# A change to a kernel

A Trainium2 kernel in raw Bass. Each change is traced through the code before it is run; then its result is given, and at the end why.

## The inputs

From the reference program:

~~~python
D_MODEL = 2048
BATCH = 1
SEQ = 256
DEPTH = 2
CHUNK = 64
Q_BLOCK = 128
MLA_HEADS = 8
Q_LORA = 512
KV_LORA = 256
NOPE_DIM = 128
ROPE_DIM = 64
QK_HEAD = NOPE_DIM + ROPE_DIM
MLA_V_DIM = 128
MLA_WIDTH = MLA_HEADS * MLA_V_DIM
ROPE_BASE = 10000.0
GLA_HEADS = 4
GLA_DK = 128
GLA_DV = 256
GLA_K_WIDTH = GLA_HEADS * GLA_DK
GLA_WIDTH = GLA_HEADS * GLA_DV
GATE_RANK = 16
GATE_TAU = 16.0
MIX_WIDTH = MLA_WIDTH + GLA_WIDTH
IN_SPLITS = (Q_LORA, KV_LORA, ROPE_DIM, GLA_K_WIDTH, GLA_K_WIDTH, GLA_WIDTH, GATE_RANK, GLA_WIDTH)
IN_DIM = sum(IN_SPLITS)
D_FF = 5632
CONV_W = 3
NORM_EPS = 1e-6
kernel_name = "hybrid_mla_gla_convffn_trunk"
_drawn_inputs = setup_inputs
def setup_inputs(seed: int = 0) -> dict:
    key = jax.random.key(seed)
    ks = jax.random.split(key, 24)
    L = DEPTH
    def nrm(k, shape, fan_in):
        return jax.random.normal(k, shape, jnp.float32) * (fan_in ** -0.5)
    def gain(k, shape):
        return 1.0 + 0.02 * jax.random.normal(k, shape, jnp.float32)
    x = jax.random.normal(ks[0], (BATCH, SEQ, D_MODEL), jnp.float32)
    positions = jnp.broadcast_to(jnp.arange(SEQ, dtype=jnp.int32), (BATCH, SEQ))
    return {
        "x": x,
        "positions": positions,
        "attn_norm": gain(ks[1], (L, D_MODEL)),
        "w_in": nrm(ks[2], (L, D_MODEL, IN_DIM), D_MODEL),
        "cq_norm": gain(ks[3], (L, Q_LORA)),
        "w_uq": nrm(ks[4], (L, Q_LORA, MLA_HEADS * QK_HEAD), Q_LORA),
        "ckv_norm": gain(ks[5], (L, KV_LORA)),
        "w_ukv": nrm(ks[6], (L, KV_LORA, MLA_HEADS * (NOPE_DIM + MLA_V_DIM)), KV_LORA),
        "q_norm": gain(ks[7], (L, QK_HEAD)),
        "k_norm": gain(ks[8], (L, QK_HEAD)),
        "w_gate": nrm(ks[9], (L, GATE_RANK, GLA_K_WIDTH), GATE_RANK),
        "b_gate": 0.1 * jax.random.normal(ks[10], (L, GLA_K_WIDTH), jnp.float32),
        "gla_out_norm": gain(ks[11], (L, GLA_DV)),
        "mla_out_norm": gain(ks[12], (L, MLA_WIDTH)),
        "w_out": nrm(ks[13], (L, MIX_WIDTH, D_MODEL), MIX_WIDTH),
        "ffn_norm": gain(ks[14], (L, D_MODEL)),
        "w_up": nrm(ks[15], (L, D_MODEL, 2 * D_FF), D_MODEL),
        "conv_w": nrm(ks[16], (L, CONV_W, 2 * D_FF), CONV_W),
        "conv_b": 0.02 * jax.random.normal(ks[17], (L, 2 * D_FF), jnp.float32),
        "w_down": nrm(ks[18], (L, D_FF, D_MODEL), D_FF),
    }
def setup_inputs(seed=0):
    import zlib
    import numpy as np
    out = dict(_drawn_inputs(seed))
    spreads = {}
    factors = {'cq_norm': 4.569,
     'q_norm': 4.064,
     'k_norm': 4.696,
     'gla_out_norm': 5.676,
     'mla_out_norm': 3.046,
     'ffn_norm': 3.231,
     'conv_b': 3.091}
    for name, (base, spread) in spreads.items():
        noise = np.random.default_rng([zlib.crc32(name.encode()), seed]).standard_normal(out[name].shape)
        drawn = base * np.exp(spread * noise) if base else spread * noise
        out[name] = __import__('jax').numpy.asarray(drawn.astype(out[name].dtype))
    for name, factor in factors.items():
        out[name] = (out[name] * factor).astype(out[name].dtype)
    return out
~~~

## The kernel

This version passes the check below. Parts that the changes do not touch are left out, as marked.

~~~python
from contextlib import ExitStack
import numpy as np
import concourse.bass as bass
from concourse import mybir
F32 = mybir.dt.float32
F32R = mybir.dt.float32r
I32 = mybir.dt.int32
ACT = mybir.ActivationFunctionType
ALU = mybir.AluOpType
AX_X = mybir.AxisListType.X
P = 128
T = 256
TT = T // P
D = 2048
KT = D // P
DEPTH = 2
EPS = 1e-6
NEG = -1e30
Q_LORA, KV_LORA, ROPE, NOPE, VD, HEADS = 512, 256, 64, 128, 128, 8
QK = NOPE + ROPE
GH, GDK, GDV, RANK, TAU, CHUNK = 4, 128, 256, 16, 16.0, 64
GK_W, GV_W = GH * GDK, GH * GDV
C_CQ, C_CKV = 0, Q_LORA
C_KR = C_CKV + KV_LORA
C_GQ = C_KR + ROPE
C_GK = C_GQ + GK_W
C_GV = C_GK + GK_W
C_A = C_GV + GV_W
C_G = C_A + RANK
D_FF = 5632
FT = D_FF // P
GROUP = 4
NG = FT // GROUP
CONV = 3
SLOTS = 3
WORDS = 2048
K_TOK = [0, 6, 10]
K_MISC = 4
K_FEAT = K_TOK[2] + 4
K_UKV = K_FEAT + 18
K_UQ = K_UKV + HEADS // 4
K_OUT = K_UQ + HEADS // 2
K_FFN = K_OUT + 16
GROUP_CHUNKS = 12
CHUNKS = K_FFN + NG * GROUP_CHUNKS
ROUNDS = CHUNKS // SLOTS
U_TOK = 0
U_FEAT = U_TOK + 3
U_UKV = U_FEAT + 9
U_UQ = U_UKV + 6
U_OUT = U_UQ + HEADS
U_FFN = U_OUT + 16
GROUP_UNITS = 12
UNITS = U_FFN + NG * GROUP_UNITS
PAIRS = UNITS // 2
assert CHUNKS % SLOTS == 0 and UNITS % 2 == 0 and K_FFN % SLOTS == 0 and U_FFN % 2 == 0
FEAT_COLS = [C_GQ, C_GQ + 256, C_CQ, C_CQ + 256, C_CKV, C_G, C_G + 256, C_G + 512, C_G + 768]
Z_GQ, Z_CQ, Z_CKV, Z_G = 0, 4, 8, 10
H_FEAT, H_UKV, H_UQ, H_FFN = 0, 9, 13, 21
HALF_COPIES = H_FFN + NG * 4
MID_UNITS = 8 + NG * 4
ROW_LOADS = DEPTH * 16
TWO_PI = 6.283185307179586
TURN_PARTS = (6.28125, 0.0019350051879882812, 3.01991598196686e-07)
NEARLY_PI = 3.1415925
ROUNDER = 12582912.0
ROPE_BASE = 10000.0
G_ATTN, G_FFN, G_CQ, G_CKV, G_MLA, G_GLA, G_QN, G_QR, G_KN, G_KR = 0, 16, 32, 36, 38, 46, 48, 49, 50, 51
GAINS = 52
FT2 = 2 * FT
PARAMS = GAINS + (CONV + 1) * FT2
CO_ID, CO_ONES, CO_SEL, CO_SUF, CO_ROT, CO_IND, CO_FREQ, CO_EPS, CO_EPSQ = 0, 128, 256, 512, 640, 768, 770, 771, 772
CONSTS = 773
class Signal:
    def __init__(self, sem, n):
        self.sem, self.n = sem, n
    def at(self, turn, count):
        return turn * self.n + count
def trunk_program(nc, t, out):
    with ExitStack() as ctx:
        def sb(name, shape, dt=F32):
            return ctx.enter_context(nc.sbuf_tensor(name, shape, dt))
        def semaphore(name):
            return ctx.enter_context(nc.semaphore(name))
        def signal(name, n):
            return Signal(semaphore(name), n)
# ... lines 87 to 89 left out
        xT = sb("xT", [P, KT, T])
# ... lines 91 to 101 left out
        params_all = sb("params_all", [P, DEPTH, PARAMS])
# ... lines 103 to 108 left out
        xtok = [z[:, 0:8, :].rearrange("p a b -> p (a b)"), qkn[:, 0:8, :].rearrange("p a b -> p (a b)")]
        rows = gv[:, :, :].rearrange("p a b -> p (a b)")
# ... lines 111 to 131 left out
        ident = cst[:, CO_ID:CO_ID + P]
# ... lines 133 to 148 left out
        G = ctx.enter_context(nc.psum_tensor("G", [P, 4, 512], F32))
        X = ctx.enter_context(nc.psum_tensor("X", [P, 4, 512], F32))
        def h_slot(which, tile):
            return (tile + 8 * which) % KT
        def turn_of(j):
            return (j + 4) % 8
        def normed_at(j):
            order = [4, 5, 6, 0, 7, 1, 2, 3]
            return sum(3 if i >= 4 else 1 for i in order[:order.index(j) + 1])
        def gain(col):
            return gains[:, col:col + 1]
        def bank2(u):
            if u >= U_FFN and (u - U_FFN) % 4 >= 2:
                return X[:, 2 * (u % 2):2 * (u % 2) + 2, :]
            return G[:, 2 * (u % 2):2 * (u % 2) + 2, :]
        def head_parts(buf, k):
            rows = buf[:, k % SLOTS, 0:4 * 2 * QK].rearrange("p (a c) -> p a c", a=4)
            as_loaded = rows.rearrange("p a (h c) -> p a h c", h=2)
# ... lines 167 to 169 left out
        raw_landed = [semaphore(f"raw_landed{s}") for s in range(SLOTS)]
        hi_ready = semaphore("hi_ready")
        lo_ready = semaphore("lo_ready")
        slot_free = semaphore("slot_free")
        unit_done = semaphore("unit_done")
        unit_free = semaphore("unit_free")
        half_copied = semaphore("half_copied")
        const_landed = semaphore("const_landed")
        rows_landed = semaphore("rows_landed")
        at_column_0 = semaphore("at_column_0")
        x_landed = semaphore("x_landed")
        zeroed = semaphore("zeroed")
        rows_turned = semaphore("rows_turned")
        rows_copied = semaphore("rows_copied")
        x_turned = semaphore("x_turned")
        x_copied = semaphore("x_copied")
        out_turned = semaphore("out_turned")
        out_copied = semaphore("out_copied")
        out_stored = semaphore("out_stored")
        params_set = signal("params_set", 1)
        gate_landed = signal("gate_landed", 32)
        misc_landed = [signal(f"misc_landed{i}", 16) for i in range(2)]
        in_squared = signal("in_squared", 8)
        in_square_used = signal("in_square_used", 6)
# ... lines 194 to 262 left out
        x_added = semaphore("x_added")
        pads_zeroed = signal("pads_zeroed", 2)
        X_ADDS = U_FFN - U_OUT + NG * 8
# ... lines 266 to 275 left out
        w_in = t["w_in"].rearrange("l (k p) n -> l p k n", p=P)
# ... lines 277 to 281 left out
        TURN_ROUNDS, TURN_PAIRS = 2 * GROUP_CHUNKS // SLOTS, GROUP_UNITS
        def mlp_order(e, l, up, down):
            r0, p0 = l * ROUNDS, l * PAIRS
            up(l, 0, 0, r0, K_FFN, p0, U_FFN)
            with e.Fori(0, (NG - 1) // 2) as j:
                r, p = r0 + j * TURN_ROUNDS, p0 + j * TURN_PAIRS
                up(l, 2 * j + 1, 1, r, K_FFN + 8, p, U_FFN + 4)
                down(l, 2 * j, 0, r, K_FFN + 16, p, U_FFN + 8)
                up(l, 2 * j + 2, 0, r, K_FFN + 20, p, U_FFN + 16)
                down(l, 2 * j + 1, 1, r, K_FFN + 28, p, U_FFN + 20)
            down(l, NG - 1, 0, r0, CHUNKS - 4, p0, UNITS - 8)
        block = ctx.enter_context(nc.Block())
        @block.sync
        def _(sp):
            def load(r, k, shape, src, at_start=False):
                n = shape[0] * shape[1]
                dst = raw[:, k % SLOTS, 0:n].rearrange("p (a b) -> p a b", a=shape[0])
                sp.wait_ge(lo_ready, r * SLOTS + k + 1)
                if at_start:
                    sp.sem_inc(at_column_0, 1)
                sp.dma_start(dst, src.rearrange("o p k n -> p (o k) n")).then_inc(raw_landed[k % SLOTS], 16)
            sp.dma_start(cst[:, :], t["consts"]).then_inc(const_landed, 16)
            for i in range(TT):
                sp.dma_start(xtok[i], t["x"][0, i * P:(i + 1) * P, :]).then_inc(x_landed, 16)
            def row(l, at, n, src):
                sp.dma_start(rows[at:at + n, l * P:(l + 1) * P], src).then_inc(rows_landed, 16)
            for l in range(DEPTH):
                row(l, G_ATTN, 16, t["attn_norm"][(l + 1) % DEPTH].rearrange("(a b) -> a b", b=P))
                row(l, G_FFN, 16, t["ffn_norm"][l].rearrange("(a b) -> a b", b=P))
                row(l, G_CQ, 4, t["cq_norm"][l].rearrange("(a b) -> a b", b=P))
                row(l, G_CKV, 2, t["ckv_norm"][l].rearrange("(a b) -> a b", b=P))
                row(l, G_MLA, 8, t["mla_out_norm"][l].rearrange("(a b) -> a b", b=P))
                row(l, G_GLA, 2, t["gla_out_norm"][l].rearrange("(a b) -> a b", b=P))
                for col, name in ((G_QN, "q_norm"), (G_KN, "k_norm")):
                    row(l, col, 1, t[name][l:l + 1, 0:NOPE])
                    for i in range(2):
                        sp.dma_start(rows[col + 1:col + 2, l * P + i * ROPE:l * P + (i + 1) * ROPE],
                                     t[name][l:l + 1, NOPE:QK]).then_inc(rows_landed, 16)
                for j in range(CONV + 1):
                    src = t["conv_w"][l, j] if j < CONV else t["conv_b"][l]
                    at = (DEPTH + l * (CONV + 1) + j) * P
                    sp.dma_start(rows[0:FT2, at:at + P], src.rearrange("(a b) -> a b", b=P)).then_inc(rows_landed, 16)
            def up(l, g, par, r, k, ur, u):
                for f in range(2):
                    for side in range(2):
                        for h in range(2):
                            load(r, k + 4 * f + 2 * side + h, (8, 256),
                                 w_up[bass.ds(l, 1), :, 8 * h:8 * h + 8,
                                      bass.ds(g * (GROUP * P) + (f * 256 + side * D_FF), 256)])
            def down(l, g, par, r, k, ur, u):
                for q in range(4):
                    load(r, k + q, (4, 512),
                         w_down[bass.ds(l, 1), :, bass.ds(g * GROUP, GROUP), 512 * q:512 * q + 512])
            with sp.Fori(0, DEPTH) as l:
                L, r = bass.ds(l, 1), l * ROUNDS
                def tokens_block(j):
                    for q in range(4):
                        c0 = C_GK + 512 * j
                        load(r, K_TOK[j] + q, (4, 512), w_in[L, :, 4 * q:4 * q + 4, c0:c0 + 512])
                tokens_block(0)
                for h in range(2):
                    k = K_MISC + h
                    dst = raw[:, k % SLOTS, 0:8 * 80].rearrange("p (a b) -> p a b", a=8)
                    sp.wait_ge(lo_ready, r * SLOTS + k + 1)
                    for a, b, c0 in ((0, ROPE, C_KR), (ROPE, ROPE + RANK, C_A)):
                        src = w_in[L, :, 8 * h:8 * h + 8, c0:c0 + b - a].rearrange("o p k n -> p (o k) n")
                        if a == 0:
                            sp.dma_start(dst[:, :, a:b], src).then_inc(raw_landed[k % SLOTS], 16)
                        else:
                            sp.dma_start(dst[:, :, a:b], src).then_inc(misc_landed[h].sem, 16)
                tokens_block(1)
                tokens_block(2)
# ... lines 354 to 359 left out
                    load(r, K_UQ + j, (4, 384), w_uq[L, :, :, 384 * j:384 * j + 384])
                for h in (1, 0):
                    for i in range(8):
                        load(r, K_OUT + 8 * (1 - h) + i, (8, 256), w_out[L, :, 8 * h:8 * h + 8, 256 * i:256 * i + 256],
                             i + h == 0)
                mlp_order(sp, l, up, down)
            for i in range(TT):
                sp.wait_ge(out_copied, 4 * (i + 1))
                sp.dma_start(out[0, i * P:(i + 1) * P, :], xtok[i]).then_inc(out_stored, 16)
            sp.wait_ge(out_stored, 16 * TT)
        @block.gpsimd
        def _(pool):
            def sum_squares(squared, used, turn):
                for i in range(1, 7):
                    pool.wait_ge(squared.sem, squared.at(turn, i + 1))
                    if i > 1:
                        pool.wait_ge(used.sem, used.at(turn, i - 1))
                    pool.tensor_tensor(sq_sum, sq[:, 0, :, :] if i == 1 else sq_sum, sq[:, i % 2, :, :],
                                       ALU.add).then_inc(used.sem, 1)
            sum_squares(in_squared, in_square_used, 0)
            with pool.Fori(0, DEPTH) as l:
                pool.wait_ge(params_set.sem, params_set.at(l, 1))
                pool.dma_start(wg[64:64 + RANK, :], t["w_gate"][bass.ds(l, 1)].rearrange("o a b -> (o a) b")).then_inc(gate_landed.sem, 16)
                pool.dma_start(wg[64 + RANK:64 + RANK + 1, :], t["b_gate"][bass.ds(l, 1)]).then_inc(gate_landed.sem, 16)
                pool.dma_start(cos[:, :].bitcast(I32), t["positions"].to_broadcast([P, T])).then_inc(positions_landed.sem, 16)
                def o_gate(h):
                    o = oT[:, :, h * T:(h + 1) * T]
                    pool.wait_ge(o_scaled.sem, o_scaled.at(l, 2 * h + 2))
                    pool.tensor_tensor(o, o, z[:, Z_G + 2 * h:Z_G + 2 * h + 2, :], ALU.mult).then_inc(o_gated.sem, 1)
                def o_round_off(h):
                    m = 8 + 2 * h
                    pool.wait_ge(o_high.sem, o_high.at(l, h + 1))
                    pool.tensor_tensor(hx[:, m:m + 2, T:2 * T], oT[:, :, h * T:(h + 1) * T],
                                       hx[:, m:m + 2, 0:T].bitcast(F32), ALU.subtract).then_inc(o_ready.sem, 1)
                pool.wait_ge(g_silu.sem, g_silu.at(l, 1))
                o_gate(0)
                for h in range(1, GH):
                    o_gate(h)
                    o_round_off(h - 1)
                o_round_off(GH - 1)
                for h in range(1, HEADS - 1):
                    pool.wait_ge(a_squared.sem, a_squared.at(l, h + 1))
                    if h > 1:
                        pool.wait_ge(a_square_used.sem, a_square_used.at(l, h - 1))
                    pool.tensor_tensor(a_sum, a_sq[:, 0, :] if h == 1 else a_sum, a_sq[:, h % 2, :],
                                       ALU.add).then_inc(a_square_used.sem, 1)
                sum_squares(ff_squared, ff_square_used, l)
                sum_squares(in_squared, in_square_used, l + 1)
        @block.scalar
        def _(act):
# ... lines 410 to 414 left out
            def split(r, k, l=None):
                n = WORDS
                if k in (K_MISC, K_MISC + 1):
                    n = 640
                    act.wait_ge(misc_landed[k - K_MISC].sem, misc_landed[k - K_MISC].at(l, 16))
                act.wait_ge(raw_landed[k % SLOTS], (r + k // SLOTS + 1) * 16)
                act.wait_ge(slot_free, r * SLOTS + k + 1)
                if K_UQ <= k < K_OUT:
                    for (_, part), (dst, _) in zip(head_parts(raw, k), head_parts(hi, k)):
                        ins = act.activation(dst, part, ACT.Copy)
                    ins.then_inc(hi_ready, 1)
                else:
                    act.activation(hi[:, k % SLOTS, 0:n], raw[:, k % SLOTS, 0:n], ACT.Copy).then_inc(hi_ready, 1)
            def copy_half(u, banks=2):
                act.activation(half[:, u % 2, 0:banks, :], bank2(u)[:, 0:banks, T:2 * T],
                               ACT.Copy).then_inc(half_copied, 1)
            def square_x(squared, used, turn, i):
                if i >= 2:
                    act.wait_ge(used.sem, used.at(turn, i - 1))
                act.activation(sq[:, i % 2, :, :], xT[:, 2 * i:2 * i + 2, :], ACT.Square).then_inc(squared.sem, 1)
            def norm_mean_root(l, which):
                act.wait_ge(norm_summed.sem, norm_summed.at(l, which + 1))
                act.activation(x_scale[:, :], X[:, which, 0:T], ACT.Sqrt, bias=eps, scale=1.0 / D).then_inc(norm_root.sem, 1)
                if which == 0:
                    act.activation(x_scale_rows, X[:, which, T:T + 2], ACT.Sqrt, bias=eps, scale=1.0 / D).then_inc(norm_root.sem, 1)
            def round_x(which, i, gain_at):
                for j in range(2):
                    tile = 2 * i + j
                    act.activation(hx[:, h_slot(which, tile), 0:T], xT[:, tile, :], ACT.Copy,
                                   scale=gain_at[:, tile:tile + 1]).then_inc(h_high.sem, 1)
            def mid_round(l, g, par, f):
                act.wait_ge(product_done.sem, product_done.at(l * NG + g, f + 1))
                m = GROUP * par + 2 * f
                act.activation(mid[:, m:m + 2, 0:T], yu, ACT.Copy).then_inc(mid_high.sem, 1)
            def up(l, g, par, r, k, ur, u):
                turn = l * NG + g
                for s in range(8):
# ... lines 452 to 460 left out
                    if s % 2:
                        act.wait_ge(slot_free, r * SLOTS + (k + s + 1 + SLOTS))
                        act.wait_ge(unit_free, ur * 2 + u + s // 2 + 1)
                        copy_half(u + s // 2)
                if k == K_FFN:
                    mid_round(l, g, par, 1)
            def down(l, g, par, r, k, ur, u):
                for q in range(4):
                    if k + q + 2 < CHUNKS:
                        split(r, k + q + 2)
                    if q == 1 and k + 4 < CHUNKS:
                        mid_round(l, g + 1, 1 - par, 1)
                    if k + 4 == CHUNKS:
                        for i in range(2 * q, 2 * q + 2):
                            act.wait_ge(unit_free, ur * 2 + u + i + 3)
                            square_x(in_squared, in_square_used, l + 1, i)
                            round_x(0, i, gains[:, G_ATTN:G_ATTN + KT])
            act.wait_ge(rows_copied, DEPTH)
            for i in range(8):
                act.wait_ge(x_copied, i + 1)
                square_x(in_squared, in_square_used, 0, i)
                round_x(0, i, params_all[:, DEPTH - 1, G_ATTN:G_ATTN + KT])
            with act.Fori(0, DEPTH) as l:
                r = l * ROUNDS
                def copy_uq(j):
                    act.wait_ge(unit_done, l * MID_UNITS + 4 + j + 1)
                    copy_half(U_UQ + 2 * j)
                    split(r, K_UQ + j + 2)
                    act.wait_ge(slot_free, r * SLOTS + K_UQ + j + 1 + SLOTS)
                    copy_half(U_UQ + 2 * j + 1, 1)
# ... lines 491 to 502 left out
                def o_round(h):
                    act.wait_ge(o_gated.sem, o_gated.at(l, h + 1))
                    act.activation(hx[:, 8 + 2 * h:10 + 2 * h, 0:T], oT[:, :, h * T:(h + 1) * T], ACT.Copy).then_inc(o_high.sem, 1)
                def qk_square(j):
                    u = U_UQ + 2 * j + 2 if j < 4 else U_UKV + (0, 1, 3, 4)[j - 4] + 1
                    act.wait_ge(unit_free, l * UNITS + u + 2)
                    if turn_of(j) >= 1:
                        act.wait_ge(qk_summed.sem, qk_summed.at(l, turn_of(j)))
                    heads = qn[:, 2 * j:2 * j + 2, :] if j < 4 else kn[:, 2 * j - 8:2 * j - 6, :]
                    act.activation(sq[:, 0, :, :], heads, ACT.Square).then_inc(qk_squared.sem, 1)
                    act.activation(sq[:, 1, 0, :], qkr[:, j, :], ACT.Square).then_inc(qk_squared.sem, 1)
                def qk_mean_root(j):
                    act.wait_ge(qk_summed.sem, qk_summed.at(l, turn_of(j) + 1))
                    act.activation(norms[:, 4 * j:4 * j + 4], X[:, j % 2, 0:4], ACT.Sqrt, bias=eps_q if j < 4 else eps,
                                   scale=1.0 if j < 4 else 1.0 / QK).then_inc(qk_root.sem, 1)
                split(r, 0)
                split(r, 1)
                for k in range(4):
                    split(r, k + 2, l)
                norm_mean_root(l, 0)
                for k in range(K_MISC, K_MISC + 2):
                    split(r, k + 2)
                act.wait_ge(slot_free, r * SLOTS + K_MISC + 2 + SLOTS)
                act.activation(rs[0:80, 0:T], X[0:80, 1, T:2 * T], ACT.Copy).then_inc(misc_half.sem, 1)
                for q in range(4):
                    split(r, K_TOK[1] + q + 2)
# ... lines 529 to 600 left out
                for h in range(HEADS):
# ... lines 602 to 613 left out
                    if h >= 2:
                        act.wait_ge(values_done.sem, values_done.at(l, h - 1))
                    act.activation(probT[:, h % 2, 0:3 * P], X[:, 2, 0:3 * P], ACT.Copy).then_inc(probs_copied.sem, 1)
                    if h >= 1:
                        a_square(l, h - 1)
# ... lines 619 to 621 left out
                for i in range(4):
                    act.wait_ge(a_scaled.sem, a_scaled.at(l, 2 * i + 2))
                    act.activation(hx[:, 2 * i:2 * i + 2, 0:T], qn[:, 2 * i:2 * i + 2, :], ACT.Copy).then_inc(a_high.sem, 1)
                for i in range(8):
                    split(r, K_OUT + 8 + i + 2)
                    act.wait_ge(unit_free, l * UNITS + U_OUT + 8 + i + 1 + 2)
                    square_x(ff_squared, ff_square_used, l, i)
                    if i < 4:
                        round_x(1, i, gains[:, G_FFN:G_FFN + KT])
                act.wait_ge(slot_free, r * SLOTS + K_FFN + SLOTS)
                for i in range(4, 8):
                    round_x(1, i, gains[:, G_FFN:G_FFN + KT])
                mlp_order(act, l, up, down)
        @block.vector
        def _(dve):
            def split(r, k):
                n = 640 if k in (K_MISC, K_MISC + 1) else WORDS
                s = k % SLOTS
                dve.wait_ge(hi_ready, r * SLOTS + k + 1)
                if K_UQ <= k < K_OUT:
                    for (_, part), (h, _), (dst, _) in zip(head_parts(raw, k), head_parts(hi, k), head_parts(lo, k)):
                        ins = dve.tensor_tensor(dst, part, h.bitcast(F32), ALU.subtract)
                    ins.then_inc(lo_ready, 1)
                else:
                    dve.tensor_tensor(lo[:, s, 0:n], raw[:, s, 0:n], hi[:, s, 0:n].bitcast(F32),
                                      ALU.subtract).then_inc(lo_ready, 1)
            def add_halves(u, dst, banks=2):
                dve.tensor_tensor(dst, bank2(u)[:, 0:banks, 0:T], half[:, u % 2, 0:banks, :],
                                  ALU.add).then_inc(unit_free, 1)
            def add_to_x(l, u, n, tile):
                two = xT[:, tile:tile + 2, :]
                dve.tensor_tensor(two, bank2(u)[:, :, 0:T], two, ALU.add).then_inc(x_added, 1)
                dve.wait_ge(x_added, l * X_ADDS + n + 1)
                dve.tensor_tensor(two, bank2(u)[:, :, T:2 * T], two, ALU.add).then_inc(unit_free, 1)
            def norm_scale_x(l, which):
                dve.wait_ge(norm_root.sem, norm_root.at(l, 2 + which))
# ... lines 658 to 660 left out
                dve.wait_ge(norm_scale.sem, norm_scale.at(l, 2 + which))
            def round_off_x(turn, which, i, gain_at):
                dve.wait_ge(h_high.sem, h_high.at(turn, 16 * which + 2 * i + 2))
                for j in range(2):
                    tile = 2 * i + j
                    h = hx[:, h_slot(which, tile), :]
                    dve.scalar_tensor_tensor(h[:, T:2 * T], xT[:, tile, :], gain_at[:, tile:tile + 1],
                                             h[:, 0:T].bitcast(F32), ALU.mult, ALU.subtract).then_inc(h_ready.sem, 1)
            def scaled(two):
                return two, two, x_scale[:, :].rearrange("p (o t) -> p o t", o=1).to_broadcast([P, 2, T]), ALU.mult
            def gated_product(l, g, f):
                turn = l * NG + g
                dve.wait_ge(conv_step.sem, conv_step.at(turn, 14 * f + 14))
                dve.wait_ge(gate_done.sem, gate_done.at(turn, f + 1))
                dve.tensor_tensor(yu, yg, yu, ALU.mult).then_inc(product_done.sem, 1)
            def mid_round_off(l, g, par, f):
                m = GROUP * par + 2 * f
                dve.wait_ge(mid_high.sem, mid_high.at(l * NG + g, f + 1))
                dve.tensor_tensor(mid[:, m:m + 2, T:2 * T], yu, mid[:, m:m + 2, 0:T].bitcast(F32),
                                  ALU.subtract).then_inc(mid_ready.sem, 1)
            def up(l, g, par, r, k, ur, u):
# ... lines 682 to 686 left out
                for s in range(8):
# ... lines 688 to 704 left out
                    add_halves(un, ub[:, :, CONV - 1:CONV - 1 + T])
                    dve.wait_ge(unit_free, ur * 2 + un + 3)
                    if s == 1:
                        dve.wait_ge(taps_set.sem, taps_set.at(turn, 1))
                    step = 14 * f + 7 * side
                    dve.tensor_tensor(*scaled(ub[:, :, CONV - 1:CONV - 1 + T])).then_inc(conv_step.sem, 1)
                    for n, j in enumerate((2, 1, 0)):
                        dve.wait_ge(conv_step.sem, conv_step.at(turn, step + 2 * n + 1))
# ... lines 713 to 720 left out
                                                         ALU.mult, ALU.add).then_inc(conv_step.sem, 1)
                if k == K_FFN:
                    gated_product(l, g, 1)
                    mid_round_off(l, g, par, 1)
            def down(l, g, par, r, k, ur, u):
                for q in range(4):
                    if k + q + 2 < CHUNKS:
                        split(r, k + q + 2)
                    if q == 0 and k + 4 < CHUNKS:
                        gated_product(l, g + 1, 1)
                    if q == 2 and k + 4 < CHUNKS:
                        mid_round_off(l, g + 1, 1 - par, 1)
                    for i in range(2):
                        if i == 0:
                            dve.wait_ge(unit_done, l * MID_UNITS + g * 4 + (8 + q + 1))
                        else:
                            dve.wait_ge(slot_free, r * SLOTS + (k + q + 1 + SLOTS))
                        add_to_x(l, u + 2 * q + i, g * 8 + (16 + 2 * q + i), 4 * q + 2 * i)
                    if k + 4 == CHUNKS and q >= 1:
                        round_off_x(l + 1, 0, 2 * q - 2, gains[:, G_ATTN:G_ATTN + KT])
                        round_off_x(l + 1, 0, 2 * q - 1, gains[:, G_ATTN:G_ATTN + KT])
                if k + 4 == CHUNKS:
                    round_off_x(l + 1, 0, 6, gains[:, G_ATTN:G_ATTN + KT])
                    round_off_x(l + 1, 0, 7, gains[:, G_ATTN:G_ATTN + KT])
            dve.sem_inc(lo_ready, SLOTS)
            dve.sem_inc(unit_free, 2)
            dve.memset(zm[64:96, :], 1.0).then_inc(zeroed, 1)
            dve.wait_ge(zeroed, 1)
            for l in range(DEPTH):
                dve.wait_ge(rows_turned, l + 1)
                dve.tensor_copy(params_all[:, l, :], G[:, l, 0:PARAMS]).then_inc(rows_copied, 1)
            dve.wait_ge(rows_copied, DEPTH)
            for s in range(8):
                dve.wait_ge(x_turned, s + 1)
                dve.tensor_copy(xT[:, 2 * s:2 * s + 2, :], X[:, s % 4, :].rearrange("p (a t) -> p a t", a=2)).then_inc(x_copied, 1)
                if s:
                    round_off_x(0, 0, s - 1, params_all[:, DEPTH - 1, G_ATTN:G_ATTN + KT])
            round_off_x(0, 0, 7, params_all[:, DEPTH - 1, G_ATTN:G_ATTN + KT])
            with dve.Fori(0, DEPTH) as l:
                r, ur = l * ROUNDS, l * PAIRS
                dve.wait_ge(h_ready.sem, h_ready.at(l, 16))
                dve.tensor_copy(gains[:, :], params_all[:, bass.ds(l, 1), 0:GAINS]
                                .rearrange("p o g -> p (o g)")).then_inc(params_set.sem, 1)
                dve.wait_ge(params_set.sem, params_set.at(l, 1))
                split(r, 0)
                split(r, 1)
                def tokens_out(j):
                    for q in range(4):
                        split(r, K_TOK[j] + q + 2)
                    dve.wait_ge(slot_free, r * SLOTS + K_TOK[j] + 4 + SLOTS)
                    if j == 0:
                        norm_scale_x(l, 0)
                    dst = gk if j == 0 else gv[:, :, 512 * (j - 1):512 * j]
                    for b in range(TT):
                        ins = dve.tensor_scalar(dst[:, b, :], bank2(U_TOK + j)[:, b, :], x_scale_rows[:, b:b + 1], None, ALU.mult)
                    ins.then_inc(unit_free, 1)
                def state_step(n):
                    dve.wait_ge(update_done.sem, update_done.at(l, n + 1))
# ... lines 779 to 793 left out
                def o_normed(h):
# ... lines 795 to 798 left out
                    for e in range(2):
                        o = oT[:, e, h * T:(h + 1) * T]
                        dve.scalar_tensor_tensor(o, o, gain(G_GLA + e), s, ALU.mult, ALU.mult).then_inc(o_scaled.sem, 1)
                tokens_out(0)
                for s in range(2):
# ... lines 804 to 807 left out
                dve.tensor_tensor(zm[0:80, :], zm[0:80, :], x_scale[0:80, :], ALU.mult).then_inc(misc_ready.sem, 1)
                dve.tensor_tensor(gain_qk, gain(G_QN), gain(G_KN), ALU.mult).then_inc(gains_joined.sem, 1)
                tokens_out(1)
                dve.wait_ge(gate_soft.sem, gate_soft.at(l, 3))
# ... lines 812 to 1005 left out
                for side in range(2):
                    dve.memset(ubuf[side][:, :, 0:CONV - 1], 0.0).then_inc(pads_zeroed.sem, 1)
                dve.wait_ge(pads_zeroed.sem, pads_zeroed.at(l, 2))
                for i in range(4, 8):
                    round_off_x(l, 1, i, gains[:, G_FFN:G_FFN + KT])
                mlp_order(dve, l, up, down)
                dve.wait_ge(unit_free, l * UNITS + UNITS + 2)
            for n in range(8):
                dve.wait_ge(out_turned, n + 1)
                dve.tensor_copy(xtok[n // 4][:, (n % 4) * 512:(n % 4 + 1) * 512], X[:, n % 4, :]).then_inc(out_copied, 1)
        @block.tensor
        def _(pe):
            def take(r, k):
                pe.wait_ge(lo_ready, r * SLOTS + (k + 1 + SLOTS))
                return hi[:, k % SLOTS, :], lo[:, k % SLOTS, :]
            def tile_pass(bank, w_hi, w_lo, x2, first, last):
                pe.matmul(bank, w_hi, x2, start=first, stop=False)
                return pe.matmul(bank[:, T:2 * T], w_lo, x2[:, 0:T], start=False, stop=last)
# ... lines 1024 to 1035 left out
            def bank_free(ur, u):
                pe.wait_ge(unit_free, ur * 2 + (u + 3 - (2 if u < U_FFN + 2 else 4)))
            def pair_chunk(r, k, u, slots, first, last, ready=None, ready_at=0):
                w_hi, w_lo = take(r, k)
                for i in range(2):
                    for a in range(8):
                        if ready is not None and i == 0 and a % 2 == 0:
                            pe.wait_ge(ready.sem, ready_at + (a + 2) // (1 if ready is h_ready else 2))
                        at = a * 256 + i * P
                        mm = tile_pass(bank2(u)[:, i, :], w_hi[:, at:at + P], w_lo[:, at:at + P],
                                       hx[:, slots + a, :], first and a == 0, last and a == 7)
                mm.then_inc(slot_free, 1)
# ... lines 1048 to 1059 left out
            def down(l, g, par, r, k, ur, u):
                pe.wait_ge(mid_ready.sem, mid_ready.at(l * NG + g, 2))
                for q in range(4):
                    w_hi, w_lo = take(r, k + q)
                    for i in range(4):
                        un = u + 2 * q + i // 2
                        if i % 2 == 0:
                            bank_free(ur, un)
                        for a in range(GROUP):
                            at = a * 512 + i * P
                            mm = tile_pass(bank2(un)[:, i % 2, :], w_hi[:, at:at + P], w_lo[:, at:at + P],
                                           mid[:, GROUP * par + a, :], a == 0, a == GROUP - 1)
                        if i == 1:
                            mm.then_inc(unit_done, 1)
                    mm.then_inc(slot_free, 1)
            pe.sem_inc(slot_free, SLOTS)
            pe.wait_ge(const_landed, 16)
            pe.wait_ge(rows_landed, ROW_LOADS * 16)
            for l in range(DEPTH):
                pe.transpose(G[:, l, 0:GAINS], rows[0:GAINS, l * P:(l + 1) * P], ident[0:GAINS, 0:GAINS])
                for j in range(CONV + 1):
                    at = (DEPTH + l * (CONV + 1) + j) * P
                    mm = pe.transpose(G[:, l, GAINS + j * FT2:GAINS + (j + 1) * FT2], rows[0:FT2, at:at + P],
                                      ident[0:FT2, 0:FT2])
                mm.then_inc(rows_turned, 1)
            pe.wait_ge(x_landed, 32)
            for s in range(8):
                if s >= 4:
                    pe.wait_ge(x_copied, s - 3)
                for j in range(2):
                    for i in range(TT):
                        mm = pe.transpose(X[:, s % 4, j * T + i * P:j * T + (i + 1) * P],
                                          xtok[i][:, (2 * s + j) * P:(2 * s + j + 1) * P], ident)
                mm.then_inc(x_turned, 1)
            pe.wait_ge(rows_copied, DEPTH)
            pe.wait_ge(x_copied, 8)
            with pe.Fori(0, DEPTH) as l:
                r, ur = l * ROUNDS, l * PAIRS
                def tokens_block(j):
                    bank_free(ur, U_TOK + j)
                    for q in range(4):
                        w_hi, w_lo = take(r, K_TOK[j] + q)
                        for a in range(4):
                            kt = 4 * q + a
                            if j == 0 and a % 2 == 0:
                                pe.wait_ge(h_ready.sem, h_ready.at(l, kt + 2))
                            for i in range(TT):
                                x_hi, x_lo = (hx[:, kt, b * T + i * P:b * T + (i + 1) * P] for b in range(2))
                                bank = bank2(U_TOK + j)[:, i, :]
                                pe.matmul(bank, x_hi, w_hi[:, 512 * a:512 * a + 512], start=kt == 0, stop=False)
                                pe.matmul(bank, x_lo, w_hi[:, 512 * a:512 * a + 512], start=False, stop=False)
                                mm = pe.matmul(bank, x_hi, w_lo[:, 512 * a:512 * a + 512], start=False, stop=kt == KT - 1)
                        mm.then_inc(slot_free, 1)
# ... lines 1113 to 1322 left out
                pe.matmul(X[:, 0, 0:T], ones, a_sq[:, 1, :], start=False, stop=True).then_inc(a_summed.sem, 1)
                out_g(7)
                for i in range(8):
                    bank_free(ur, U_OUT + 8 + i)
                    pair_chunk(r, K_OUT + 8 + i, U_OUT + 8 + i, 0, True, True, a_ready if i == 0 else None, a_ready.at(l, 0))
                mlp_order(pe, l, up, down)
            pe.wait_ge(unit_free, UNITS * DEPTH + 2)
            for n in range(8):
                if n >= 4:
                    pe.wait_ge(out_copied, n - 3)
                for i in range(4):
                    mm = pe.transpose(X[:, n % 4, i * P:(i + 1) * P],
                                      xT[:, 4 * (n % 4) + i, (n // 4) * P:(n // 4 + 1) * P], ident)
                mm.then_inc(out_turned, 1)
def shape_constants():
    c = np.zeros((P, CONSTS), np.float32)
    at = np.arange(P)
    c[:, CO_ID:CO_ID + P] = np.eye(P)
    c[:, CO_ONES:CO_ONES + P] = 1
# ... lines 1342 to 1355 left out
def kernel(**inputs):
# ... lines 1357 to 1360 left out
    for name, a in [*inputs.items(), ("consts", shape_constants())]:
        a = np.ascontiguousarray(a)
        arrays[f"in_{name}"] = a
        aps[name] = nc.dram_tensor(f"in_{name}", a.shape, mybir.dt.from_np(a.dtype), kind="ExternalInput").ap()
    out = nc.dram_tensor("out_0", (1, T, D), F32, kind="ExternalOutput").ap()
# ... lines 1366 to 1369 left out
~~~

## The check

Each version is built for the chip and then run in the instruction-level simulator with its race detector on. The run must end, and the outputs must be finite and agree with the reference within bounds. A version can fail by a data race, a semaphore race, a deadlock, NaN or inf, wrong values, a read of memory that it has not written, or a refusal by the build. The simulator fills memory that was never written with NaN and refuses most reads of bytes that still belong to an earlier tile. The race detector takes semaphore waits and drains, with what follows from them, as order. Queue order serves between TensorE's matmuls and transposes, except in the row-tile case below; on another engine it does not order a compute instruction's write after an earlier compute instruction's read, whatever the distance. It also counts as data races, when nothing orders them, two engines on one PSUM bank and 32-partition quadrant, reads included; two matmuls from different row tiles of one tiling mode into one bank and quadrant; and two Pool instructions in which different Q7 cores both read or both write the same 16 partitions, the cores being counted from each operand's start partition. A wait on an engine's compute instruction covers its earlier compute instructions. Most reads of SBUF or PSUM bytes last written under another tensor's name are refused, padding included.

## Change 1, to the kernel above

~~~diff
--- before.py
+++ after.py
@@ -53,13 +53,14 @@
 GROUP_UNITS = 12
 UNITS = U_FFN + NG * GROUP_UNITS
 PAIRS = UNITS // 2
+assert DEPTH == 2
 assert CHUNKS % SLOTS == 0 and UNITS % 2 == 0 and K_FFN % SLOTS == 0 and U_FFN % 2 == 0
 FEAT_COLS = [C_GQ, C_GQ + 256, C_CQ, C_CQ + 256, C_CKV, C_G, C_G + 256, C_G + 512, C_G + 768]
 Z_GQ, Z_CQ, Z_CKV, Z_G = 0, 4, 8, 10
 H_FEAT, H_UKV, H_UQ, H_FFN = 0, 9, 13, 21
 HALF_COPIES = H_FFN + NG * 4
 MID_UNITS = 8 + NG * 4
-ROW_LOADS = DEPTH * 16
+ROW_LOADS = 11 + 3 * DEPTH
 TWO_PI = 6.283185307179586
 TURN_PARTS = (6.28125, 0.0019350051879882812, 3.01991598196686e-07)
 NEARLY_PI = 3.1415925
@@ -157,6 +158,10 @@
             return sum(3 if i >= 4 else 1 for i in order[:order.index(j) + 1])
         def gain(col):
             return gains[:, col:col + 1]
+        def x_bank(s):
+            return (X, G)[s // 4][:, s % 4, :]
+        def out_bank(n):
+            return G[:, n % 4, :] if n < 6 else X[:, n % 4, :]
         def bank2(u):
             if u >= U_FFN and (u - U_FFN) % 4 >= 2:
                 return X[:, 2 * (u % 2):2 * (u % 2) + 2, :]
@@ -184,7 +189,7 @@
         x_turned = semaphore("x_turned")
         x_copied = semaphore("x_copied")
         out_turned = semaphore("out_turned")
-        out_copied = semaphore("out_copied")
+        out_copied = [semaphore(f"out_copied{i}") for i in range(TT)]
         out_stored = semaphore("out_stored")
         params_set = signal("params_set", 1)
         gate_landed = signal("gate_landed", 32)
@@ -305,22 +310,27 @@
                 sp.dma_start(xtok[i], t["x"][0, i * P:(i + 1) * P, :]).then_inc(x_landed, 16)
             def row(l, at, n, src):
                 sp.dma_start(rows[at:at + n, l * P:(l + 1) * P], src).then_inc(rows_landed, 16)
+            def both_rows(at, n, src):
+                sp.dma_start(rows[at:at + n, 0:DEPTH * P].rearrange("a (l b) -> a l b", l=DEPTH),
+                             src.rearrange("l (a b) -> a l b", b=P)).then_inc(rows_landed, 16)
             for l in range(DEPTH):
                 row(l, G_ATTN, 16, t["attn_norm"][(l + 1) % DEPTH].rearrange("(a b) -> a b", b=P))
-                row(l, G_FFN, 16, t["ffn_norm"][l].rearrange("(a b) -> a b", b=P))
-                row(l, G_CQ, 4, t["cq_norm"][l].rearrange("(a b) -> a b", b=P))
-                row(l, G_CKV, 2, t["ckv_norm"][l].rearrange("(a b) -> a b", b=P))
-                row(l, G_MLA, 8, t["mla_out_norm"][l].rearrange("(a b) -> a b", b=P))
-                row(l, G_GLA, 2, t["gla_out_norm"][l].rearrange("(a b) -> a b", b=P))
-                for col, name in ((G_QN, "q_norm"), (G_KN, "k_norm")):
-                    row(l, col, 1, t[name][l:l + 1, 0:NOPE])
-                    for i in range(2):
-                        sp.dma_start(rows[col + 1:col + 2, l * P + i * ROPE:l * P + (i + 1) * ROPE],
-                                     t[name][l:l + 1, NOPE:QK]).then_inc(rows_landed, 16)
-                for j in range(CONV + 1):
-                    src = t["conv_w"][l, j] if j < CONV else t["conv_b"][l]
-                    at = (DEPTH + l * (CONV + 1) + j) * P
-                    sp.dma_start(rows[0:FT2, at:at + P], src.rearrange("(a b) -> a b", b=P)).then_inc(rows_landed, 16)
+            both_rows(G_FFN, 16, t["ffn_norm"])
+            both_rows(G_CQ, 4, t["cq_norm"])
+            both_rows(G_CKV, 2, t["ckv_norm"])
+            both_rows(G_MLA, 8, t["mla_out_norm"])
+            both_rows(G_GLA, 2, t["gla_out_norm"])
+            for col, name in ((G_QN, "q_norm"), (G_KN, "k_norm")):
+                both_rows(col, 1, t[name][:, 0:NOPE])
+                for i in range(2):
+                    sp.dma_start(rows[col + 1:col + 2, 0:DEPTH * P].rearrange("a (l b) -> a l b", l=DEPTH)[:, :, i * ROPE:(i + 1) * ROPE],
+                                 t[name][:, NOPE:QK].rearrange("l (a b) -> a l b", b=ROPE)).then_inc(rows_landed, 16)
+            for l in range(DEPTH):
+                at = (DEPTH + l * (CONV + 1)) * P
+                sp.dma_start(rows[0:FT2, at:at + CONV * P].rearrange("a (j b) -> a j b", j=CONV),
+                             t["conv_w"][l].rearrange("j (a b) -> a j b", b=P)).then_inc(rows_landed, 16)
+                sp.dma_start(rows[0:FT2, at + CONV * P:at + (CONV + 1) * P],
+                             t["conv_b"][l].rearrange("(a b) -> a b", b=P)).then_inc(rows_landed, 16)
             def up(l, g, par, r, k, ur, u):
                 for f in range(2):
                     for side in range(2):
@@ -332,13 +342,17 @@
                 for q in range(4):
                     load(r, k + q, (4, 512),
                          w_down[bass.ds(l, 1), :, bass.ds(g * GROUP, GROUP), 512 * q:512 * q + 512])
+            def first_chunks(r, k, layer):
+                for q in range(2):
+                    load(r, k + q, (4, 512), w_in[layer:layer + 1, :, 4 * q:4 * q + 4, C_GK:C_GK + 512])
+            first_chunks(0, 0, 0)
             with sp.Fori(0, DEPTH) as l:
                 L, r = bass.ds(l, 1), l * ROUNDS
-                def tokens_block(j):
-                    for q in range(4):
+                def tokens_block(j, first=0):
+                    for q in range(first, 4):
                         c0 = C_GK + 512 * j
                         load(r, K_TOK[j] + q, (4, 512), w_in[L, :, 4 * q:4 * q + 4, c0:c0 + 512])
-                tokens_block(0)
+                tokens_block(0, 2)
                 for h in range(2):
                     k = K_MISC + h
                     dst = raw[:, k % SLOTS, 0:8 * 80].rearrange("p (a b) -> p a b", a=8)
@@ -363,10 +377,13 @@
                         load(r, K_OUT + 8 * (1 - h) + i, (8, 256), w_out[L, :, 8 * h:8 * h + 8, 256 * i:256 * i + 256],
                              i + h == 0)
                 mlp_order(sp, l, up, down)
-            for i in range(TT):
-                sp.wait_ge(out_copied, 4 * (i + 1))
-                sp.dma_start(out[0, i * P:(i + 1) * P, :], xtok[i]).then_inc(out_stored, 16)
-            sp.wait_ge(out_stored, 16 * TT)
+                first_chunks(r, CHUNKS, DEPTH - 1)
+            for n in range(8):
+                g, i = n // 2, n % 2
+                sp.wait_ge(out_copied[i], g + 1)
+                sp.dma_start(out[0, i * P:(i + 1) * P, 512 * g:512 * g + 512],
+                             xtok[i][:, 512 * g:512 * g + 512]).then_inc(out_stored, 16)
+            sp.wait_ge(out_stored, 16 * 8)
         @block.gpsimd
         def _(pool):
             def sum_squares(squared, used, turn):
@@ -466,8 +483,7 @@
                     mid_round(l, g, par, 1)
             def down(l, g, par, r, k, ur, u):
                 for q in range(4):
-                    if k + q + 2 < CHUNKS:
-                        split(r, k + q + 2)
+                    split(r, k + q + 2)
                     if q == 1 and k + 4 < CHUNKS:
                         mid_round(l, g + 1, 1 - par, 1)
                     if k + 4 == CHUNKS:
@@ -475,11 +491,15 @@
                             act.wait_ge(unit_free, ur * 2 + u + i + 3)
                             square_x(in_squared, in_square_used, l + 1, i)
                             round_x(0, i, gains[:, G_ATTN:G_ATTN + KT])
+            split(0, 0)
             act.wait_ge(rows_copied, DEPTH)
+            act.wait_ge(x_copied, 8)
             for i in range(8):
-                act.wait_ge(x_copied, i + 1)
+                round_x(0, i, params_all[:, DEPTH - 1, G_ATTN:G_ATTN + KT])
+                if i == 1:
+                    split(0, 1)
+            for i in range(8):
                 square_x(in_squared, in_square_used, 0, i)
-                round_x(0, i, params_all[:, DEPTH - 1, G_ATTN:G_ATTN + KT])
             with act.Fori(0, DEPTH) as l:
                 r = l * ROUNDS
                 def copy_uq(j):
@@ -515,8 +535,6 @@
                     act.wait_ge(qk_summed.sem, qk_summed.at(l, turn_of(j) + 1))
                     act.activation(norms[:, 4 * j:4 * j + 4], X[:, j % 2, 0:4], ACT.Sqrt, bias=eps_q if j < 4 else eps,
                                    scale=1.0 if j < 4 else 1.0 / QK).then_inc(qk_root.sem, 1)
-                split(r, 0)
-                split(r, 1)
                 for k in range(4):
                     split(r, k + 2, l)
                 norm_mean_root(l, 0)
@@ -632,6 +650,9 @@
                 for i in range(4, 8):
                     round_x(1, i, gains[:, G_FFN:G_FFN + KT])
                 mlp_order(act, l, up, down)
+            for g in range(4):
+                act.wait_ge(out_turned, 2 * g + 2)
+                act.activation(xtok[1][:, g * 512:(g + 1) * 512], out_bank(2 * g + 1), ACT.Copy).then_inc(out_copied[1], 1)
         @block.vector
         def _(dve):
             def split(r, k):
@@ -724,7 +745,7 @@
                     mid_round_off(l, g, par, 1)
             def down(l, g, par, r, k, ur, u):
                 for q in range(4):
-                    if k + q + 2 < CHUNKS:
+                    if k + q + 2 <= CHUNKS:
                         split(r, k + q + 2)
                     if q == 0 and k + 4 < CHUNKS:
                         gated_product(l, g + 1, 1)
@@ -736,6 +757,8 @@
                         else:
                             dve.wait_ge(slot_free, r * SLOTS + (k + q + 1 + SLOTS))
                         add_to_x(l, u + 2 * q + i, g * 8 + (16 + 2 * q + i), 4 * q + 2 * i)
+                    if k + q + 2 > CHUNKS:
+                        split(r, k + q + 2)
                     if k + 4 == CHUNKS and q >= 1:
                         round_off_x(l + 1, 0, 2 * q - 2, gains[:, G_ATTN:G_ATTN + KT])
                         round_off_x(l + 1, 0, 2 * q - 1, gains[:, G_ATTN:G_ATTN + KT])
@@ -746,24 +769,24 @@
             dve.sem_inc(unit_free, 2)
             dve.memset(zm[64:96, :], 1.0).then_inc(zeroed, 1)
             dve.wait_ge(zeroed, 1)
+            for s in range(8):
+                dve.wait_ge(x_turned, s + 1)
+                dve.tensor_copy(xT[:, 2 * s:2 * s + 2, :], x_bank(s).rearrange("p (a t) -> p a t", a=2)).then_inc(x_copied, 1)
             for l in range(DEPTH):
                 dve.wait_ge(rows_turned, l + 1)
-                dve.tensor_copy(params_all[:, l, :], G[:, l, 0:PARAMS]).then_inc(rows_copied, 1)
+                dve.tensor_copy(params_all[:, l, :], X[:, l, 0:PARAMS]).then_inc(rows_copied, 1)
             dve.wait_ge(rows_copied, DEPTH)
-            for s in range(8):
-                dve.wait_ge(x_turned, s + 1)
-                dve.tensor_copy(xT[:, 2 * s:2 * s + 2, :], X[:, s % 4, :].rearrange("p (a t) -> p a t", a=2)).then_inc(x_copied, 1)
-                if s:
-                    round_off_x(0, 0, s - 1, params_all[:, DEPTH - 1, G_ATTN:G_ATTN + KT])
-            round_off_x(0, 0, 7, params_all[:, DEPTH - 1, G_ATTN:G_ATTN + KT])
+            split(0, 0)
+            for i in range(8):
+                round_off_x(0, 0, i, params_all[:, DEPTH - 1, G_ATTN:G_ATTN + KT])
+                if i == 1:
+                    split(0, 1)
             with dve.Fori(0, DEPTH) as l:
                 r, ur = l * ROUNDS, l * PAIRS
                 dve.wait_ge(h_ready.sem, h_ready.at(l, 16))
                 dve.tensor_copy(gains[:, :], params_all[:, bass.ds(l, 1), 0:GAINS]
                                 .rearrange("p o g -> p (o g)")).then_inc(params_set.sem, 1)
                 dve.wait_ge(params_set.sem, params_set.at(l, 1))
-                split(r, 0)
-                split(r, 1)
                 def tokens_out(j):
                     for q in range(4):
                         split(r, K_TOK[j] + q + 2)
@@ -1010,9 +1033,9 @@
                     round_off_x(l, 1, i, gains[:, G_FFN:G_FFN + KT])
                 mlp_order(dve, l, up, down)
                 dve.wait_ge(unit_free, l * UNITS + UNITS + 2)
-            for n in range(8):
-                dve.wait_ge(out_turned, n + 1)
-                dve.tensor_copy(xtok[n // 4][:, (n % 4) * 512:(n % 4 + 1) * 512], X[:, n % 4, :]).then_inc(out_copied, 1)
+            for g in range(4):
+                dve.wait_ge(out_turned, 2 * g + 1)
+                dve.tensor_copy(xtok[0][:, g * 512:(g + 1) * 512], out_bank(2 * g)).then_inc(out_copied[0], 1)
         @block.tensor
         def _(pe):
             def take(r, k):
@@ -1074,23 +1097,22 @@
                     mm.then_inc(slot_free, 1)
             pe.sem_inc(slot_free, SLOTS)
             pe.wait_ge(const_landed, 16)
+            pe.wait_ge(x_landed, 32)
+            for s in range(8):
+                for j in range(2):
+                    for i in range(TT):
+                        mm = pe.transpose(x_bank(s)[:, j * T + i * P:j * T + (i + 1) * P],
+                                          xtok[i][:, (2 * s + j) * P:(2 * s + j + 1) * P], ident)
+                mm.then_inc(x_turned, 1)
             pe.wait_ge(rows_landed, ROW_LOADS * 16)
             for l in range(DEPTH):
-                pe.transpose(G[:, l, 0:GAINS], rows[0:GAINS, l * P:(l + 1) * P], ident[0:GAINS, 0:GAINS])
+                pe.wait_ge(x_copied, l + 1)
+                pe.transpose(X[:, l, 0:GAINS], rows[0:GAINS, l * P:(l + 1) * P], ident[0:GAINS, 0:GAINS])
                 for j in range(CONV + 1):
                     at = (DEPTH + l * (CONV + 1) + j) * P
-                    mm = pe.transpose(G[:, l, GAINS + j * FT2:GAINS + (j + 1) * FT2], rows[0:FT2, at:at + P],
+                    mm = pe.transpose(X[:, l, GAINS + j * FT2:GAINS + (j + 1) * FT2], rows[0:FT2, at:at + P],
                                       ident[0:FT2, 0:FT2])
                 mm.then_inc(rows_turned, 1)
-            pe.wait_ge(x_landed, 32)
-            for s in range(8):
-                if s >= 4:
-                    pe.wait_ge(x_copied, s - 3)
-                for j in range(2):
-                    for i in range(TT):
-                        mm = pe.transpose(X[:, s % 4, j * T + i * P:j * T + (i + 1) * P],
-                                          xtok[i][:, (2 * s + j) * P:(2 * s + j + 1) * P], ident)
-                mm.then_inc(x_turned, 1)
             pe.wait_ge(rows_copied, DEPTH)
             pe.wait_ge(x_copied, 8)
             with pe.Fori(0, DEPTH) as l:
@@ -1326,13 +1348,13 @@
                     bank_free(ur, U_OUT + 8 + i)
                     pair_chunk(r, K_OUT + 8 + i, U_OUT + 8 + i, 0, True, True, a_ready if i == 0 else None, a_ready.at(l, 0))
                 mlp_order(pe, l, up, down)
-            pe.wait_ge(unit_free, UNITS * DEPTH + 2)
             for n in range(8):
-                if n >= 4:
-                    pe.wait_ge(out_copied, n - 3)
+                pe.wait_ge(unit_free, UNITS * DEPTH + (2 if n >= 6 else 0))
+                if 4 <= n < 6:
+                    pe.wait_ge(out_copied[n % 2], 1)
                 for i in range(4):
-                    mm = pe.transpose(X[:, n % 4, i * P:(i + 1) * P],
-                                      xT[:, 4 * (n % 4) + i, (n // 4) * P:(n // 4 + 1) * P], ident)
+                    mm = pe.transpose(out_bank(n)[:, i * P:(i + 1) * P],
+                                      xT[:, 4 * (n // 2) + i, (n % 2) * P:(n % 2 + 1) * P], ident)
                 mm.then_inc(out_turned, 1)
 def shape_constants():
     c = np.zeros((P, CONSTS), np.float32)
~~~

### Trace

1. Hunks in the diff's order.
- Constants: `assert DEPTH == 2`; `ROW_LOADS = 11 + 3 * DEPTH`, which feeds the `rows_landed` wait.
- Helpers: `x_bank(s)` and `out_bank(n)` over PSUM tensors X and G. `out_copied` becomes two semaphores.
- SP prologue: parameter rows are loaded for both layers at once. `first_chunks` loads weight chunks 0 and 1 ahead of the loop and again at each layer's end as 186 and 187.
- SP tail: eight stores of 512 columns, `out_stored` 128.
- ACT: `split` in `down` is unconditional; prologue splits 0 and 1; rounds come before squares; ACT copies out `xtok[1]`.
- DVE: splits 186 and 187 in the last `down`; x copies precede the parameter copies; it copies out `xtok[0]`.
- PE: x transposes come first, into X then G; parameter rows go to X; output goes to G, then X.

2. Row loads. `row` issues 2. `both_rows` issues 5 for the wide gains and 2 for q and k. The rotary halves add 2*2 = 4, and the convolution adds 2 per layer, or 4. The sum is 17 = 11 + 3*2, so 272 is exact. Coverage of `rows[0:52]` is 0-16, 16-32, 32-36, 36-38, 38-46, 46-48, 48, 49, 50, 51, each over columns 0-255. Rows 49 and 51 receive two 64-column halves per layer. Convolution rows are 0-87, from column 256 for layer 0 and 768 for layer 1, with three 128-wide pieces and then the bias. These are the columns that `at = (DEPTH + l * (CONV + 1) + j) * P` reads. Shapes match: `[n,2,128]`, `[1,2,64]`, `[88,3,128]`. The partition stays in dim 0 and the later steps stay inside the row, as the Trainium skill's DMA page requires for the SBUF side. Nothing is left unwritten.

3. Prologue PSUM. PE writes s=0..3 to X0-X3 and s=4..7 to G0-G3, all eight different, so no reuse wait is needed. Does the parameter transpose into X0 overtake the DVE read of X0? `pe.wait_ge(x_copied, l + 1)` gives 1 for X0 and 2 for X1, and DVE copies in order s=0,1,... By then DVE reads X1 or later for l=0, and X2 or later for l=1. `PARAMS` = 52 + 4*88 = 404, within 512. DVE reads X0 and X1 after `rows_turned`. Before the layer, PE waits `rows_copied` 2 and `x_copied` 8, so G and X are both evacuated before the token products. No two engines meet on a bank.

4. Prologue ACT and DVE. ACT `split(0, 0)` needs `raw_landed[0]` 16 and `slot_free` 1. SP's load needs `lo_ready` 1. `dve.sem_inc(lo_ready, SLOTS)` and `pe.sem_inc(slot_free, SLOTS)` come first on their queues, so both are met. ACT then waits `rows_copied` and `x_copied` 8, which DVE reaches without any split. DVE `split(0, 0)` needs `hi_ready` 1, already issued. Rounds 0 and 1 give `h_high` 4, DVE passes 2 and 4, and both engines then do chunk 1. Could the late squares block? They wait only for Pool's `in_square_used`, and Pool waits only for `in_squared`; no cycle. Same-engine reads of `xT` by `round_off_x` follow `h_high`, which followed ACT's `x_copied` wait, so the DVE write is ordered.

5. Chunk pipeline. CHUNKS = 54 + 11*12 = 186, ROUNDS = 62. Chunk 186 uses slot 0, and its raw wait is `(r + 62 + 1) * 16`. In layer 0 that slot had 62 loads, and chunk 186 makes 63. Layer 1 starts at r=62, and its chunk 3 waits for 64. The numbering is continuous. SP's load of 186 waits `lo_ready` 187, that is 184 splits: chunk 183 is done, the former owner of slot 0. In layer 1 the same numbers shift by 186; the final dummy chunks read `w_in[1:2]`, in bounds. ACT's split waits for the landing of both, so they do not remain in flight.

6. The last `down` as a deadlock question; k=182, u=166.
- q=0 and q=1 split 184 and 185 on both engines as before.
- q=2: ACT's split 186 waits `slot_free` 187, meaning PE finished 183, which is q=1. PE's q=1 needs older bank releases and the split of 183, which is done. DVE splits 186, then adds units 170 and 171; ACT's waits for those units come after its split. No cycle.
- q=3: ACT's split 187 waits for PE's 184. Its bank wait is on units 166 and 167, already added. DVE first adds 172 and 173, needing PE's chunk 185, whose split is done, then splits 187. ACT waits for units 172 and 173 only after giving `hi_ready`. DVE's later `round_off_x` 4 and 5 need rounds from ACT's q=2, and 6 and 7 those of q=3.
All advance. For earlier groups k+q+2 stays below 186, so the new tests choose the old branch.

7. Slot overwrites. Writing `lo` slot 1 for 187 must follow PE's reads of 184: DVE waits `hi_ready`, raised by ACT after `slot_free` 188. Writing `hi` must follow DVE's earlier reads: raw landing follows the load, which waited `lo_ready`. At the next layer ACT begins with chunk 2, DVE with chunk 2 in `tokens_out(0)`, and PE's `take(r, 0)` needs `lo_ready` r*3+4, which is 186's split. Nothing is split twice or skipped.

8. Output readiness. n<6 waits `unit_free` 348; with the initial 2 this means 346 of 348 units, lacking only layer 1's units 172 and 173. Those add to tiles 12-15 (`4 * q + 2 * i`, q=3). n<6 transposes tiles 0-11, and n=6,7 wait for 350. Is `bank2` clear? Units 172 and 173 are 130 and 131 past U_FFN, remainder 2 and 3, so they sit in X0-X3. Units 170 and 171 sat in G and are released. So G can be written while DVE reads X, and X2 and X3 are touched only at 350.

9. Output reuse and copies. n=4 writes G0 after `out_copied[0]` 1, the copy of n=0. n=5 writes G1 after `out_copied[1]` 1, the copy of n=1. n=6,7 use X2 and X3, new banks. DVE reads n=0,2,4,6 after 1,3,5,7 turns; ACT reads 1,3,5,7 after 2,4,6,8. Banks G0,G2,G0,X2 and G1,G3,G1,X3 never coincide. Each semaphore has one incrementing engine, so SP's `out_copied[i] >= g+1` has one meaning.
ACT writes `xtok[1]`, part of `qkn`; ScalarE may read PSUM and write SBUF. Earlier users fed PE's finished products, ahead of `out_turned`. Column 512*g holds tiles 4g to 4g+3 of token half i, matching the store. Eight stores give 128.

10. Left-out lines (norm sums, the aliasing of `sq`, lines 410-414) are not judged; nothing printed changes their counts. The riskiest new access is the early transpose into G at n<6 beside the last additions. `UNITS * DEPTH` together with `bank2` placing 172 and 173 in X closes it. The split of 187 after the adds is next, closed by ACT needing only chunk 184. No fault was found, so the forecast is a pass.

Verdict before the run: it passes the check (chance of passing: 89 in 100).

### Result

The version passed the check.

## Why change 1 passed

A near version deadlocked:

~~~text
DeadlockException: Deadlock detected!
simulate(): machine quiescent with 8 timeline(s) still parked — deadlock:
  The program has branches, so an instruction said to be still to come may never run.
  Core 0: PE is stuck at I-4245 (EventSemaphore, just before kernel.py:1110): rows_landed (Sem110) is 272 and must be >= 304. Everything found on this core that adds to it has run; SP I-71 (DMACopy, kernel.py:332) is the last in program order.
  Core 0: PL is stuck at I-878 (TensorTensor, kernel.py:394): in_squared (Sem126) is 0 and must be >= 2. ACT I-1073 (Activation, kernel.py:451) would add 1, but comes 19 instructions after I-1053, where ACT is stuck; 15 more instructions would add to it.
[cut]
~~~

From that version to this one:

~~~diff
--- before.py
+++ after.py
@@ -61,5 +61,5 @@
 HALF_COPIES = H_FFN + NG * 4
 MID_UNITS = 8 + NG * 4
-ROW_LOADS = 13 + 3 * DEPTH
+ROW_LOADS = 11 + 3 * DEPTH
 TWO_PI = 6.283185307179586
 TURN_PARTS = (6.28125, 0.0019350051879882812, 3.01991598196686e-07)
~~~

The likeliest break was the recount of parameter loads. PE's only gate on them is `pe.wait_ge(rows_landed, ROW_LOADS * 16)`, so the constant must equal the DMAs that increment `rows_landed`.

Printed DMAs: 2 from `row` for `attn_norm`, 5 wide gains by `both_rows`, 2 for `q_norm` and `k_norm`, 4 rotary halves, and 2 per layer for `conv_w` and `conv_b`, or 4. That is 17, and 17*16 = 272. `ROW_LOADS = 11 + 3 * DEPTH` is 17, so the wait is met exactly when every row has landed.

The near version had `13 + 3 * DEPTH`, or 19, and waited for 304. Its message says the semaphore "is 272 and must be >= 304" and that everything that adds to it has run: two DMAs, 32 counts, never existed. PE never issued the parameter transposes, so DVE never raised `rows_copied`. ACT likely parked at `act.wait_ge(rows_copied, DEPTH)`, ahead of its squares, which fits Pool's `in_squared` at 0.

The deciding rule is the code's: each of these DMAs adds 16, and a wait above the total of all increments never passes; the message confirms it. A smaller constant could have let PE read rows that had not landed (not run).

On a chip. No chip run of this version is shown, and a pass in the simulator leaves that open.

The trace in hindsight. Step 2 decided it: it recounted 17 loads and concluded "so 272 is exact", the very value in the near version's message. No step's conclusion is false; step 4's "Pool waits only for `in_squared`" leaves out Pool's wait on `in_square_used`, which its own earlier additions raise, so there is still no cycle. The other counts hold: CHUNKS 186, UNITS 174, the 348 and 350 waits, and units 172 and 173 in X. Step 10 called the early transposes into G the riskiest access, while the near version failed at the count. Step 9's claim that earlier users of `xtok[1]` finish "ahead of `out_turned`" rests partly on left-out lines. In simulation the pass settles that doubt and the aliasing step 10 set aside.

To carry over. When a change merges or splits DMAs that share one completion semaphore, count the DMAs issued, loops included, and compare that count times the increment with the wait constant.
